# A change to a kernel

A Trainium2 kernel in raw Bass. Each change is traced through the code before it is run; then its result is given, and at the end why.

## The inputs

From the reference program:

~~~python
D_MODEL = 1024
BATCH = 1
SEQ = 256
DEPTH = 2
CHUNK = 64
N_HEADS = 16
N_KV_HEADS = 4
HEAD_DIM = 64
WINDOW = 128
WINDOW_CHUNKS = WINDOW // CHUNK
BAND = WINDOW_CHUNKS * CHUNK
CONV_DIM = 512
CONV_WIDTH = 31
D_FF = 2816
N_EXPERTS = 8
TOP_K = 2
D_FF_EXPERT = 3584
ALPHA = (2.0 * DEPTH) ** 0.25
BETA = (8.0 * DEPTH) ** -0.25
LN_EPS = 1e-5
Q_DIM = N_HEADS * HEAD_DIM
KV_DIM = N_KV_HEADS * HEAD_DIM
IN_DIM = Q_DIM + 2 * KV_DIM + 2 * CONV_DIM + 2 * D_MODEL
N_DENSE = (DEPTH + 1) // 2
N_MOE = DEPTH // 2
MASK_VALUE = -1e30
kernel_name = "hybrid_conformer_swa_sink_moe_trunk"
_drawn_inputs = setup_inputs
def setup_inputs(seed: int = 0) -> dict:
    key = jax.random.key(seed)
    ks = jax.random.split(key, 24)
    f32 = jnp.float32
    D = D_MODEL
    def nrm(k, shape, std):
        return jax.random.normal(k, shape, f32) * std
    x = nrm(ks[0], (BATCH, SEQ, D), 1.0)
    c = nrm(ks[1], (BATCH, D), 1.0)
    w_ada = nrm(ks[2], (DEPTH, D, 6 * D), 0.5 * D ** -0.5)
    gate_offset = jnp.tile(jnp.concatenate([jnp.zeros((2 * D,), f32), jnp.ones((D,), f32)]), 2)
    b_ada = nrm(ks[3], (DEPTH, 6 * D), 0.02) + gate_offset
    col_scale = jnp.concatenate([jnp.ones((Q_DIM + KV_DIM,), f32), jnp.full((KV_DIM,), BETA, f32),
                                 jnp.ones((2 * CONV_DIM + 2 * D,), f32)])
    w_in = nrm(ks[4], (DEPTH, D, IN_DIM), D ** -0.5) * col_scale
    conv_dw_w = nrm(ks[5], (DEPTH, CONV_WIDTH, CONV_DIM), CONV_WIDTH ** -0.5)
    conv_dw_b = nrm(ks[6], (DEPTH, CONV_DIM), 0.02)
    conv_ln_g = 1.0 + nrm(ks[7], (DEPTH, CONV_DIM), 0.02)
    conv_ln_b = nrm(ks[8], (DEPTH, CONV_DIM), 0.02)
    w_conv_out = nrm(ks[9], (DEPTH, CONV_DIM, D), CONV_DIM ** -0.5)
    w_attn_out = nrm(ks[10], (DEPTH, Q_DIM, D), Q_DIM ** -0.5)
    attn_sinks = nrm(ks[11], (DEPTH, N_HEADS), 0.5)
    w_o = nrm(ks[12], (DEPTH, D, D), BETA * D ** -0.5)
    post_ln_g = 1.0 + nrm(ks[13], (DEPTH, 2, D), 0.02)
    post_ln_b = nrm(ks[14], (DEPTH, 2, D), 0.02)
    ffn_w1 = nrm(ks[15], (N_DENSE, D, D_FF), D ** -0.5)
    ffn_w3 = nrm(ks[16], (N_DENSE, D, D_FF), D ** -0.5)
    ffn_w2 = nrm(ks[17], (N_DENSE, D_FF, D), BETA * D_FF ** -0.5)
    moe_router = nrm(ks[18], (N_MOE, D, N_EXPERTS), D ** -0.5)
    moe_w1 = nrm(ks[19], (N_MOE, N_EXPERTS, D, D_FF_EXPERT), D ** -0.5)
    moe_w3 = nrm(ks[20], (N_MOE, N_EXPERTS, D, D_FF_EXPERT), D ** -0.5)
    moe_w2 = nrm(ks[21], (N_MOE, N_EXPERTS, D_FF_EXPERT, D), BETA * D_FF_EXPERT ** -0.5)
    return {"x": x, "c": c, "w_ada": w_ada, "b_ada": b_ada, "w_in": w_in,
            "conv_dw_w": conv_dw_w, "conv_dw_b": conv_dw_b, "conv_ln_g": conv_ln_g, "conv_ln_b": conv_ln_b,
            "w_conv_out": w_conv_out, "w_attn_out": w_attn_out, "attn_sinks": attn_sinks, "w_o": w_o,
            "post_ln_g": post_ln_g, "post_ln_b": post_ln_b,
            "ffn_w1": ffn_w1, "ffn_w3": ffn_w3, "ffn_w2": ffn_w2,
            "moe_router": moe_router, "moe_w1": moe_w1, "moe_w3": moe_w3, "moe_w2": moe_w2}
def setup_inputs(seed=0):
    import zlib
    import numpy as np
    out = dict(_drawn_inputs(seed))
    spreads = {}
    factors = {'conv_dw_b': 4.455, 'conv_ln_g': 8.0, 'conv_ln_b': 5.363, 'attn_sinks': 8.0}
    for name, (base, spread) in spreads.items():
        noise = np.random.default_rng([zlib.crc32(name.encode()), seed]).standard_normal(out[name].shape)
        drawn = base * np.exp(spread * noise) if base else spread * noise
        out[name] = __import__('jax').numpy.asarray(drawn.astype(out[name].dtype))
    for name, factor in factors.items():
        out[name] = (out[name] * factor).astype(out[name].dtype)
    return out
~~~

## The kernel

This version passes the check below. Parts that the changes do not touch are left out, as marked.

~~~python
from contextlib import ExitStack
import concourse.bass as bass
from concourse import mybir
F32 = mybir.dt.float32
F32R = mybir.dt.float32r
I32 = mybir.dt.int32
ALU = mybir.AluOpType
ACT = mybir.ActivationFunctionType
AX = mybir.AxisListType
P = 128
D = 1024
KB = D // P
S = 256
TB = S // P
DEPTH = 2
HEADS, KV_HEADS, HD = 16, 4, 64
GRP = HEADS // KV_HEADS
CHUNK = 64
CONV = 512
CB = CONV // P
TAPS = 31
PAD = TAPS - 1
DFF = 2816
FT = 256
NFT = DFF // FT
# ... lines 26 to 31 left out
FAR = -1e38
SLOTS = 7
# ... lines 34 to 54 stand in the diff
        else:
            out.append(step)
    assert not ada
    return out
def all_steps():
    steps = []
# ... lines 61 to 72 stand in the diff
    load = []
    for kind, l, i in steps:
# ... lines 75 to 81 left out
def trunk(nc, x, c, w_ada, b_ada, w_in, conv_dw_w, conv_dw_b, conv_ln_g, conv_ln_b, w_conv_out,
          w_attn_out, attn_sinks, w_o, post_ln_g, post_ln_b, ffn_w1, ffn_w3, ffn_w2, moe_router,
          moe_w1, moe_w3, moe_w2, out):
    steps = all_steps()
    load = granules(steps)
    ring_no = {g: n for n, g in enumerate(load)}
    split_no = {g: n for n, g in enumerate(g for g in load if g[0] != "ada")}
    ada_no = {g: n for n, g in enumerate(g for g in load if g[0] == "ada")}
    R0, K0 = len(load), len(split_no)
    def landed(n):
        return n % SLOTS, 16 * (n // SLOTS + 1)
    with ExitStack() as ctx:
        def sb(name, shape, dt=F32):
            return ctx.enter_context(nc.sbuf_tensor(name, shape, dt))
        def sem(name):
            return ctx.enter_context(nc.semaphore(name))
        ring = sb("ring", [P, SLOTS, GRAIN])
        w_hi = sb("w_hi", [P, AHEAD, GRAIN], F32R)
        w_lo = sb("w_lo", [P, AHEAD, GRAIN], F32R)
        in_hi = sb("in_hi", [P, KB, S], F32R)
        in_lo = sb("in_lo", [P, KB, S], F32R)
        mid_hi = sb("mid_hi", [P, KB, S], F32R)
        mid_lo = sb("mid_lo", [P, KB, S], F32R)
        x_tok = sb("x_tok", [P, TB, D])
        xn = sb("xn", [P, TB, D])
# ... lines 107 to 114 left out
        ident = sb("ident", [P, P])
        ones = sb("ones", [P, P])
        before = sb("before", [P, P])
# ... lines 118 to 121 left out
        w_router = sb("w_router", [P, KB, E])
# ... lines 123 to 134 stand in the diff
        rs = sb("rs", [P, 2])
# ... lines 136 to 139 left out
        ps = ctx.enter_context(nc.psum_tensor("ps", [P, 8, 512], F32))
# ... lines 141 to 157 left out
        gT = part(2 * KB, S)
        probs = part(8, S)
        pT = part(GRP, 3 * P)
# ... lines 161 to 166 stand in the diff
        at[0] = 0
# ... lines 168 to 198 left out
        router_split = sem("router_split")
        consts = sem("consts")
# ... lines 201 to 207 left out
        wts_used = sem("wts_used")
        ada_used = sem("ada_used")
# ... lines 210 to 219 left out
        zT_hi_ready = sem("zT_hi_ready")
        zT_lo_ready = sem("zT_lo_ready")
        mg_hi_ready = sem("mg_hi_ready")
        mg_lo_ready = sem("mg_lo_ready")
# ... lines 224 to 232 left out
        q_ready = sem("q_ready")
# ... lines 234 to 238 left out
        exp_ready = sem("exp_ready")
        probs_ready = sem("probs_ready")
        probsT_done = sem("probsT_done")
        pT_ready = sem("pT_ready")
        pv_done = sem("pv_done")
        oT_ready = sem("oT_ready")
        convT_done = sem("convT_done")
        cvar_ready = sem("cvar_ready")
        csd_ready = sem("csd_ready")
# ... lines 248 to 253 stand in the diff
        diag_ready = sem("diag_ready")
# ... lines 255 to 258 left out
        stats = sem("stats")
# ... lines 260 to 304 left out
        moe2 = moe_w2.rearrange("a e (kb p) n -> (a e) p kb n", p=P)
# ... lines 306 to 311 stand in the diff
        def _(pe):
            holder = [None] * 8
            turn, size = [0], [8]
# ... lines 315 to 330 left out
            def product(to, stat, stat_at, mov, mov_at, start, stop):
                (sh, sl), (mh, ml) = stat, mov
                nc.tensor.matmul(to, sh[stat_at], mh[mov_at], start=start, stop=False, skip_group_check=True)
                nc.tensor.matmul(to, sh[stat_at], ml[mov_at], start=False, stop=False, skip_group_check=True)
                return nc.tensor.matmul(to, sl[stat_at], mh[mov_at], start=False, stop=stop, skip_group_check=True)
            whole = slice(None)
            layer_in, inner = (in_hi, in_lo), (mid_hi, mid_lo)
            def block(n, k=P):
                return slice(k * n, k * n + k)
# ... lines 340 to 378 left out
                    mm.then_inc(turn_done, 1)
# ... lines 380 to 385 stand in the diff
                    for g in range(2):
                        w = split((kind, l, i, g))
                        for j in range(4):
                            for k in range(4):
                                if j == 0:
                                    input_ready(l, kind, 4 * g + k)
# ... lines 392 to 397 stand in the diff
                bk = take(("kv", l, 0), (kv_ready, 5 * l + 4))
                bv = take(("kv", l, 1), (kv_ready, 5 * l + 5))
                for g in range(2):
                    w = split(("kv", l, 0, g))
                    for j in range(2):
                        for k in range(4):
# ... lines 404 to 406 left out
                            mm = product(ps[:, bv, block(j, S)], layer_in, (whole, 4 * g + k, block(j)),
                                         w, (whole, k, slice(256, 512)), start=first, stop=last)
# ... lines 409 to 416 stand in the diff
                    b = take(("scores", l, g, i), (biased, 16 * l + h + 1))
# ... lines 418 to 422 left out
            def probs_turn(l, g):
                pe.wait_ge(probs_ready, 8 * (4 * l + g + 1))
                for i in range(GRP):
# ... lines 426 to 432 stand in the diff
                b = take(("pv", l, g), (oT_ready, 4 * l + g + 1))
                for i in range(GRP):
                    half, c0 = HD * (i % 2), S * (i // 2)
# ... lines 436 to 448 left out
            def norm_turn(l, _):
                pe.wait_ge(zn_ready, 2 * (l + 1))
                for j in range(2):
                    b = take(("normT", l, j), (zT_ready, 4 * l + 2 * j + 2))
                    for cb in (2 * j, 2 * j + 1):
                        for t in range(TB):
                            mm = nc.tensor.transpose(
                                ps[:, b, S * (cb % 2) + P * t:S * (cb % 2) + P * t + P],
# ... lines 457 to 486 stand in the diff
                for h in range(2):
# ... lines 488 to 502 left out
            def ffn_down(l, f):
# ... lines 504 to 509 left out
                for h in range(2):
                    for t in range(TB):
                        for j in range(2):
# ... lines 513 to 518 stand in the diff
                pe.wait_ge(in_lo_ready, 16)
# ... lines 520 to 622 left out
        def _(act):
# ... lines 624 to 626 left out
            act.wait_ge(consts, 4)
            b = bank_of[("cols", 0)]
            for j, r in enumerate((128, 64, 124, 124)):
                nc.scalar.copy(cols[:, P * j:P * j + r], ps[:, b, P * j:P * j + r]).then_inc(cols_ready, 1)
            act.wait_ge(cols_ready, 4)
            nc.scalar.activation(c_act[:, :], cols[:, C_C:C_C + KB], ACT.Silu).then_inc(c_ready, 1)
            def weights_done(step):
# ... lines 634 to 643 stand in the diff
                nc.scalar.copy(w_hi[:, k % AHEAD, :], ring[:, slot, :]).then_inc(hi_ready, 1)
            def ada(l, i):
                n = 12 * l + i
                act.wait_ge(ada_used, 2 * (n + 1))
                if n:
                    act.wait_ge(ada_cols_done, n)
                nc.scalar.copy(mod_part[:, :], ps[:, bank_of[("ada", l, i)], :]).then_inc(mod_part_ready, 1)
# ... lines 651 to 688 left out
            def gate(l, i):
                weights_done(("gate", l, i))
                for h in range(2):
                    kb = 4 * i + 2 * h
                    nc.scalar.activation(gT[:, kb:kb + 2, :].rearrange("p a b -> p (a b)"),
# ... lines 694 to 709 stand in the diff
                nc.scalar.copy(mid_hi[:, 2 * g:2 * g + 2, :].rearrange("p a b -> p (a b)"),
                               ps[:, bank_of[("pv", l, g)], :]).then_inc(o_hi_ready, 1)
            def conv_turn(l, _):
                for t in range(TB):
                    act.wait_ge(cvar_ready, 2 * l + t + 1)
                    nc.scalar.activation(sd[:, t:t + 1], mv[:, t, 1:2], ACT.Sqrt, bias=epsc[:, 0:1]).then_inc(csd_ready, 1)
            def norm_turn(l, _):
                for j in range(2):
                    act.wait_ge(normT_done, 2 * l + j + 1)
                    for cb in (2 * j, 2 * j + 1):
# ... lines 720 to 731 stand in the diff
                    act.wait_ge(y_gained, 4 * s)
# ... lines 733 to 753 left out
            def ffn_down(l, f):
                if f == NFT - 1:
                    residual(1)
            def router(l, _):
                act.wait_ge(gap_ready, 1)
# ... lines 759 to 777 stand in the diff
                                         bias=shift_c[:, 3, j:j + 1], scale=scale_c[:, 3, j:j + 1]).then_inc(hTi_ready, 1)
# ... lines 779 to 782 left out
            nc.scalar.copy(hTi_hi, hTi).then_inc(hTi_hi_ready, 1)
# ... lines 784 to 817 left out
        def _(dve):
            count = [0]
            def link(ins):
                count[0] += 1
                ins.then_inc(dve_chain, 1)
                dve.wait_ge(dve_chain, count[0])
# ... lines 824 to 834 left out
            def weights_done(step):
                dve.wait_ge(wts_used, used(step))
            split_order = [g for g in load if g[0] != "ada"]
            def low(k):
                slot, _ = landed(R0 + k - K0 if k >= K0 else ring_no[split_order[k]])
                dve.wait_ge(hi_ready, k + 1)
                nc.vector.tensor_tensor(w_lo[:, k % AHEAD, :], ring[:, slot, :], w_hi[:, k % AHEAD, :].bitcast(F32),
                                        ALU.subtract).then_inc(lo_ready, 1)
# ... lines 843 to 848 left out
                            nc.vector.tensor_scalar(hT[:, kb, :], ps[:, bank_of[("turn", s, j)], S * (kb % 2):S * (kb % 2) + S],
                                                    scale_c[:, s, kb:kb + 1], shift_c[:, s, kb:kb + 1],
                                                    ALU.mult, ALU.add).then_inc(hT_dve, 1)
# ... lines 852 to 866 left out
            def taps(l, a, z):
                base = CB * TAPS * l
                for n in range(a, z):
# ... lines 870 to 876 left out
                    else:
                        dve.wait_ge(conv_step, base + n - CB + 1)
                        ins = nc.vector.scalar_tensor_tensor(out=conv[:, cb, :], in0=zp[:, cb, j:j + S], scalar=w,
                                                             in1=conv[:, cb, :], op0=ALU.mult, op1=ALU.add)
# ... lines 881 to 917 stand in the diff
                nc.vector.tensor_tensor(mid_lo[:, v, :].rearrange("p a b -> p (a b)"), ps[:, bank_of[("pv", l, g)], :],
# ... lines 919 to 927 stand in the diff
                    dve.wait_ge(convT_done, 2 * l + t + 1)
                    link(nc.vector.bn_stats(bn[:, t, 0, :], bank))
                    nc.vector.bn_aggr(mv[:, t, :], bn[:, t, 0, :]).then_inc(cvar_ready, 1)
                dve.wait_ge(convT_done, 2 * (l + 1))
                for t in range(TB):
                    dve.wait_ge(csd_ready, 2 * l + t + 1)
                    link(nc.vector.reciprocal(rs[:, t:t + 1], sd[:, t:t + 1]))
# ... lines 935 to 981 stand in the diff
                    nc.vector.bn_aggr(mv[:, t, :], bn[:, t, :, :].rearrange("p a b -> p (a b)")).then_inc(var_ready, 1)
                dve.wait_ge(var_ready, 2 * (s + 1))
                for t in range(TB):
                    dve.wait_ge(sd_ready, 2 * s + t + 1)
                    link(nc.vector.reciprocal(rs[:, t:t + 1], sd[:, t:t + 1]))
# ... lines 987 to 994 stand in the diff
                weights_done(("ffn_up", 0, f))
# ... lines 996 to 998 left out
                nc.vector.tensor_tensor(hid_d[:, f % 2, :], ps[:, bank_of[("ffn_up", f, 1)], :], gated_d[:, f % 2, :],
                                        ALU.mult).then_inc(hid_ready, 1)
                dve.wait_ge(hid_hi_ready, f + 1)
                v = slice(2 * (f % 2), 2 * (f % 2) + 2)
                nc.vector.tensor_tensor(mid_lo[:, v, :].rearrange("p a b -> p (a b)"), hid_d[:, f % 2, :],
                                        mid_hi[:, v, :].bitcast(F32).rearrange("p a b -> p (a b)"),
# ... lines 1005 to 1013 stand in the diff
                pair = lambda n: route[:, n, 0:2]
                wide = lambda n: route[:, n, 0:2].unsqueeze(2).to_broadcast([P, TB, E])
                dve.wait_ge(router_in, 16)
# ... lines 1017 to 1023 stand in the diff
                link(nc.vector.tensor_copy(r(1), lg))
# ... lines 1025 to 1044 left out
            def ranks(l, _):
# ... lines 1046 to 1062 left out
                for m in range(MAX_ITEMS - E):
# ... lines 1064 to 1068 left out
                    for t in range(TB):
# ... lines 1070 to 1072 left out
                                                     None, ALU.add))
                        link(nc.vector.tensor_tensor(route[:, 4, 0:E], pick, route[:, 14, E * t:E * t + E], ALU.mult))
# ... lines 1075 to 1081 stand in the diff
            for kind, l, i in steps:
# ... lines 1083 to 1092 stand in the diff
                for k in mine[:-1]:
# ... lines 1094 to 1105 left out
            def gathered():
                for j in range(4, 8):
                    nc.vector.tensor_scalar(hTi[:, j, :], ps[:, 6, P * (j - 4):P * (j - 4) + P],
                                            scale_c[:, 3, j:j + 1], shift_c[:, 3, j:j + 1],
                                            ALU.mult, ALU.add).then_inc(hTi_ready, 1)
# ... lines 1111 to 1116 stand in the diff
            gathered_low()
            n_items = dve.value_load(items_i[0:1, 0:1], min_val=E, max_val=MAX_ITEMS)
            with dve.Fori(0, n_items) as it:
                def item_low(j):
                    slot = (R0 + j) % SLOTS
                    n = (K0 + j) % AHEAD
                    dve.wait_ge(hi_ready, it * ITEM_GRAINS + (K0 + j + 1))
# ... lines 1124 to 1153 left out
                for n, (h, t) in enumerate(((0, 0), (0, 1), (1, 0), (1, 1))):
                    dve.wait_ge(scatter_done, it * 4 + (n + 2))
                    if n == 0:
# ... lines 1157 to 1163 stand in the diff
            dve.wait_ge(fin_in, 32)
            dve.wait_ge(xn_ready, 8)
            for t in range(TB):
                link(nc.vector.tensor_tensor(xn[:, t, :], xn[:, t, :], fin_g, ALU.mult))
                nc.vector.tensor_tensor(xn[:, t, :], xn[:, t, :], fin_b, ALU.add).then_inc(out_ready, 1)
        @block.gpsimd
        def _(pool):
            count = [0]
            def link(ins):
                count[0] += 1
                ins.then_inc(pool_chain, 1)
                pool.wait_ge(pool_chain, count[0])
# ... lines 1176 to 1178 left out
            nc.gpsimd.memset(ones[:, :], 1.0).then_inc(consts, 1)
            nc.gpsimd.iota(iota_i.rearrange("p (a b) -> p a b", a=TB), pattern=[[P, TB], [-1, S]], base=0,
                           channel_multiplier=1).then_inc(consts, 1)
# ... lines 1182 to 1184 left out
                link(nc.gpsimd.memset(pick4[32 * j:32 * j + 1, :], 1.0))
# ... lines 1186 to 1192 stand in the diff
                l, base = s // 2, 3 * (s % 2)
# ... lines 1194 to 1254 left out
        def _(sp):
# ... lines 1256 to 1266 left out
            for n, g in enumerate(load):
# ... lines 1268 to 1275 left out
                sp.dma_start(cut_in(ring[:, n % SLOTS, :], rows_of(g[0])), source(g)).then_inc(slot_in[n % SLOTS], 16)
            order = [None] * ITEM_GRAINS
            for f in range(NET):
                for g in range(2):
                    order[up_at(f) + g] = (moe1, f, g)
                    order[up_at(f) + 2 + g] = (moe3, f, g)
                    order[down_at(f) + g] = (moe2, f, g)
            def fetch(it, e, j):
                w, f, g = order[j % ITEM_GRAINS]
                sp.wait_ge(lo_ready, it * ITEM_GRAINS + (K0 + j - SLOTS + 1))
                if w is moe2:
                    src = w[bass.ds(e, 1), :, 4 * f + 2 * g:4 * f + 2 * g + 2, :]
                else:
                    src = w[bass.ds(e, 1), :, 4 * g:4 * g + 4, ET * f:ET * f + ET]
                slot = (R0 + j) % SLOTS
                sp.dma_start(cut_in(ring[:, slot, :], 2 if w is moe2 else 4),
                             src.rearrange("a p k n -> (a p) k n")).then_inc(slot_in[slot], 16)
# ... lines 1293 to 1330 left out
~~~

## The check

Each version is built for the chip and then run in the instruction-level simulator with its race detector on. The run must end, and the outputs must be finite and agree with the reference within bounds. A version can fail by a data race, a semaphore race, a deadlock, NaN or inf, wrong values, a read of memory that it has not written, or a refusal by the build. The simulator fills memory that was never written with NaN and refuses most reads of bytes that still belong to an earlier tile.

## Change 1, to the kernel above

~~~diff
--- before.py
+++ after.py
@@ -34,21 +34,21 @@
 GRAIN = 2048
 AHEAD = 3
 ITEM_GRAINS = 6 * NET
-TAPS_STEP = 8
+TAPS_STEP = 9
 MAX_ITEMS = E + 3
 C_BADA, C_LNG, C_LNB, C_C, C_CG, C_CB, C_DWB, C_DW = 0, 96, 128, 160, 168, 176, 184, 256
 def mixing_steps(l):
-    ada = [(0, i) for i in range(4, 12)] if l == 0 else [(1, i) for i in range(9, 12)]
-    main = [("u", l, 0), ("u", l, 1), ("q", l, 0), ("q", l, 1), ("kv", l, 0), ("scores", l, 0),
-            ("gate", l, 0), ("probsT", l, 0), ("pv", l, 0), ("scores", l, 1),
-            ("gate", l, 1), ("probsT", l, 1), ("pv", l, 1), ("scores", l, 2),
-            ("gate", l, 2), ("probsT", l, 2), ("pv", l, 2), ("scores", l, 3),
-            ("gate", l, 3), ("probsT", l, 3), ("pv", l, 3), ("attn_out", l, 0), ("convT", l, 0),
-            ("attn_out", l, 1), ("normT", l, 0), ("gains", 2 * l, 0), ("conv_out", l, 0),
+    ada = [(0, i) for i in range(4, 10)] if l == 0 else [(1, 6), (1, 7)]
+    main = [("u", l, 0), ("u", l, 1), ("kv", l, 0), ("q", l, 0), ("scores", l, 0), ("q", l, 1),
+            ("scores", l, 1), ("probsT", l, 0), ("gate", l, 0), ("pv", l, 0),
+            ("scores", l, 2), ("probsT", l, 1), ("gate", l, 1), ("pv", l, 1),
+            ("scores", l, 3), ("probsT", l, 2), ("gate", l, 2), ("pv", l, 2),
+            ("probsT", l, 3), ("gate", l, 3), ("pv", l, 3), ("convT", l, 0), ("attn_out", l, 0),
+            ("normT", l, 0), ("gains", 2 * l, 0), ("conv_out", l, 0), ("attn_out", l, 1),
             ("w_o", l, 0), ("w_o", l, 1)]
     out = []
     for n, step in enumerate(main):
-        fill = n >= 1 and step[0] in ("u", "q", "kv", "gate") and ada
+        fill = ada and step[0] in ("u", "kv", "q", "gate") and (n >= 2 or l == 0)
         if fill:
             al, ai = ada.pop(0)
             out += [("ada", al, ai), step, ("ada_cols", al, ai)]
@@ -61,12 +61,19 @@
     for i in range(4):
         steps += [("ada", 0, i), ("ada_cols", 0, i)]
     steps += [("turn", 0, 0)] + mixing_steps(0)
-    steps += [("turn", 1, 0), ("ffn_up", 0, 0), ("ffn_up", 0, 1), ("ffn_down", 0, 0)]
+    steps += [("ada", 0, 10), ("ada", 0, 11), ("ada_cols", 0, 10), ("turn", 1, 0), ("ada_cols", 0, 11)]
+    steps += [("ffn_up", 0, 0), ("ffn_up", 0, 1), ("ffn_down", 0, 0)]
     for f in range(2, NFT):
-        steps += [("ada", 1, f - 2), ("ffn_up", 0, f), ("ada_cols", 1, f - 2), ("ffn_down", 0, f - 1)]
+        if f < 6:
+            steps += [("ada", 1, f - 2), ("ffn_up", 0, f), ("ada_cols", 1, f - 2), ("ffn_down", 0, f - 1)]
+        else:
+            steps += [("ffn_up", 0, f), ("ffn_down", 0, f - 1)]
     steps += [("gains", 1, 0), ("ffn_down", 0, NFT - 1)]
-    steps += [("turn", 2, 0)] + mixing_steps(1)
-    steps += [("turn", 3, 0), ("router", 1, 0), ("ranks", 1, 0), ("gains", 3, 0)]
+    steps += [("ada", 1, 4), ("ada", 1, 5), ("ada_cols", 1, 4), ("turn", 2, 0), ("ada_cols", 1, 5)]
+    steps += mixing_steps(1)
+    steps += [("ada", 1, 8), ("ada", 1, 9), ("ada_cols", 1, 8), ("ada_cols", 1, 9), ("turn", 3, 0),
+              ("router", 1, 0), ("ada", 1, 10), ("ada", 1, 11), ("ada_cols", 1, 10), ("ranks", 1, 0),
+              ("ada_cols", 1, 11), ("gains", 3, 0)]
     return steps
 SPLIT_STEPS = ("u", "q", "kv", "gate", "conv_out", "attn_out", "w_o", "ffn_up", "ffn_down")
 def granules(steps):
@@ -123,12 +130,8 @@
         router_hi = sb("router_hi", [P, KB, E], F32R)
         router_lo = sb("router_lo", [P, KB, E], F32R)
         epsc = sb("epsc", [P, 1])
-        st_max = sb("st_max", [P, 8])
-        st_neg = sb("st_neg", [P, 8])
-        st_dsink = sb("st_dsink", [P, 8])
-        st_den = sb("st_den", [P, 8])
-        st_esink = sb("st_esink", [P, 8])
-        st_rden = sb("st_rden", [P, 8])
+        st_max, st_neg, st_dsink, st_den, st_esink, st_rden = (
+            sb(f"st_{name}", [P, 2, 8]) for name in ("max", "neg", "dsink", "den", "esink", "rden"))
         bn = sb("bn", [P, 2, 2, 6])
         mv = sb("mv", [P, 2, 2])
         sd = sb("sd", [P, 2])
@@ -161,6 +164,7 @@
         zn = conv.rearrange("p a b -> p (a b)").rearrange("p (a b) -> p a b", a=TB)
         zT = qT[:, 0:CB, :]
         hT = gT[:, 0:KB, :]
+        probs_of = (probs, xn.rearrange("p t (a b) -> p (t a) b", b=S))
         gains = probs[:, 0:4, :].rearrange("p a b -> p (a b)")
         lnbuf = probs[:, 4:8, :].rearrange("p a b -> p (a b)")
         assert at[0] == 13432
@@ -248,6 +252,10 @@
         zn_ready = sem("zn_ready")
         normT_done = sem("normT_done")
         zT_ready = sem("zT_ready")
+        rden_ready = sem("rden_ready")
+        conv_bank = sem("conv_bank")
+        attn_bank = sem("attn_bank")
+        y_part = sem("y_part")
         gated_conv = sem("gated_conv")
         gated_attn = sem("gated_attn")
         merged = sem("merged")
@@ -306,6 +314,8 @@
         def used(step):
             kind, l, i = step
             return split_no[(kind, l, i, 0 if kind == "ffn_down" else 1)] + 1
+        def merged_at(kb):
+            return (kb + CB) % KB
         bank_of = {}
         block = ctx.enter_context(nc.Block())
         @block.tensor
@@ -380,6 +390,8 @@
             def input_ready(l, kind, kb):
                 if kind == "u":
                     pe.wait_ge(in_lo_ready, 8 * l + kb // 2 + 1)
+                if kind == "attn_out":
+                    pe.wait_ge(oT_ready, 4 * l + kb // 2 + 1)
             def project(kind, freed_by, act=layer_in):
                 def run(l, i):
                     banks = [take((kind, l, i, h), freed_by(l, i, h)) for h in range(2)]
@@ -392,6 +404,8 @@
                                 mm = product(ps[:, banks[j // 2], block(j % 2, S)], w, (whole, k, block(j)),
                                              act, (whole, 4 * g + k),
                                              start=(g == 0 and k == 0 and j % 2 == 0), stop=(g == 1 and k == 3))
+                            if kind == "attn_out" and g == 1 and j == 1:
+                                mm.then_inc(attn_bank, 1)
                         mm.then_inc(wts_used, 1)
                 return run
             def kv(l, _):
@@ -409,8 +423,9 @@
                     mm.then_inc(wts_used, 1)
             def scores(l, g):
                 if g == 0:
-                    pe.wait_ge(q_ready, 4 * (l + 1))
                     pe.wait_ge(kv_ready, 5 * (l + 1))
+                if g % 2 == 0:
+                    pe.wait_ge(q_ready, 4 * l + g + 2)
                 for i in range(GRP):
                     h = GRP * g + i
                     half = HD * (h % 2)
@@ -426,7 +441,7 @@
                     b = take(("probsT", l, g, i), (pT_ready, 16 * l + GRP * g + i + 1))
                     for n, (t, kb) in enumerate(((0, 0), (1, 0), (1, 1))):
                         mm = nc.tensor.transpose(ps[:, b, P * n:P * n + P],
-                                                 probs[:, 2 * i + t, P * kb:P * kb + P], ident[:, :])
+                                                 probs_of[g % 2][:, 2 * i + t, P * kb:P * kb + P], ident[:, :])
                     mm.then_inc(probsT_done, 1)
             def pv(l, g):
                 pe.wait_ge(pT_ready, 16 * l + GRP * (g + 1))
@@ -457,30 +472,32 @@
                                 zn[:, t, P * cb:P * cb + P], ident[:, :])
                     mm.then_inc(normT_done, 1)
             def conv_out(l, _):
-                pe.wait_ge(zT_lo_ready, l + 1)
                 banks = [take(("conv_out", l, j), (gated_conv, 4 * l + j + 1)) for j in range(4)]
                 for g in range(2):
+                    pe.wait_ge(zT_lo_ready, 2 * l + g + 1)
                     w = split(("conv_out", l, 0, g))
                     for j in range(8):
                         for k in range(2):
                             mm = product(ps[:, banks[j // 2], block(j % 2, S)], w, (whole, k, block(j)),
                                          layer_in, (whole, 2 * g + k),
                                          start=(g == 0 and k == 0 and j % 2 == 0), stop=(g == 1 and k == 1))
+                        if g == 1 and j % 2 and j < 7:
+                            mm.then_inc(conv_bank, 1)
                     mm.then_inc(wts_used, 1)
             def attn_out(l, i):
-                if i == 0:
-                    pe.wait_ge(oT_ready, 4 * (l + 1))
                 project("attn_out", lambda l, i, h: (gated_attn, 4 * l + 2 * i + h + 1), inner)(l, i)
             def out_proj(l, i):
-                if i == 0:
-                    pe.wait_ge(mg_lo_ready, 4 * (l + 1))
                 banks = [take(("y", 2 * l, t, i), (y_gained, 8 * l + 2 * i + t + 1)) for t in range(TB)]
                 for g in range(2):
                     w = split(("w_o", l, i, g))
                     for t in range(TB):
                         for k in range(4):
-                            mm = product(ps[:, banks[t], :], inner, (whole, 4 * g + k, block(t)), w, (whole, k),
-                                         start=(g == 0 and k == 0), stop=(g == 1 and k == 3))
+                            if i == 0 and t == 0:
+                                pe.wait_ge(mg_lo_ready, 4 * l + (4 * g + k) // 2 + 1)
+                            mm = product(ps[:, banks[t], :], layer_in, (whole, merged_at(4 * g + k), block(t)),
+                                         w, (whole, k), start=(g == 0 and k == 0), stop=(g == 1 and k == 3))
+                        if g == 1 and t == 0:
+                            mm.then_inc(y_part, 1)
                     mm.then_inc(wts_used, 1)
             def spread_gains(s, _):
                 pe.wait_ge(diag_ready, s + 1)
@@ -513,6 +530,8 @@
                             mm = product(ps[:, 4 + 2 * t + h, :], inner, (whole, 2 * (f % 2) + j, block(t)),
                                          w, (whole, j, block(h, 512)),
                                          start=(f == 0 and j == 0), stop=(f == NFT - 1 and j == 1))
+                        if f == NFT - 1 and (h, t) != (1, 1):
+                            mm.then_inc(y_part, 1)
                 mm.then_inc(wts_used, 1)
             def router(l, _):
                 pe.wait_ge(router_split, 2)
@@ -634,10 +653,7 @@
                 act.wait_ge(wts_used, used(step))
             split_order = [g for g in load if g[0] != "ada"]
             def high(k):
-                if k >= K0:
-                    slot, value = landed(R0 + k - K0)
-                else:
-                    slot, value = landed(ring_no[split_order[k]])
+                slot, value = landed(R0 + k - K0 if k >= K0 else ring_no[split_order[k]])
                 act.wait_ge(slot_in[slot], value)
                 if k >= AHEAD:
                     act.wait_ge(wts_used, k - AHEAD + 1)
@@ -694,16 +710,22 @@
                                          ps[:, bank_of[("gate", l, i, h)], :], ACT.Sigmoid).then_inc(gate_ready, 1)
             def scores(l, g):
                 n = 4 * l + g
+                pr = probs_of[g % 2]
                 act.wait_ge(max_ready, n + 1)
-                nc.scalar.activation(st_esink[:, :], st_dsink[:, :], ACT.Exp).then_inc(exp_ready, 1)
+                nc.scalar.activation(st_esink[:, g % 2, :], st_dsink[:, g % 2, :], ACT.Exp).then_inc(exp_ready, 1)
                 for j in range(8):
-                    nc.scalar.activation(probs[:, j, :], probs[:, j, :], ACT.Exp, bias=st_neg[:, j:j + 1],
-                                         accum_out=st_den[:, j:j + 1]).then_inc(exp_ready, 1)
+                    nc.scalar.activation(pr[:, j, :], pr[:, j, :], ACT.Exp, bias=st_neg[:, g % 2, j:j + 1],
+                                         accum_out=st_den[:, g % 2, j:j + 1]).then_inc(exp_ready, 1)
             def probs_turn(l, g):
+                n = 4 * l + g
+                pr = probs_of[g % 2]
+                act.wait_ge(rden_ready, n + 1)
+                for j in range(8):
+                    nc.scalar.mul(pr[:, j, :], pr[:, j, :], st_rden[:, g % 2, j:j + 1]).then_inc(probs_ready, 1)
                 for i in range(GRP):
-                    act.wait_ge(probsT_done, 16 * l + GRP * g + i + 1)
-                    if i == 0 and 4 * l + g:
-                        act.wait_ge(pv_done, 4 * l + g)
+                    act.wait_ge(probsT_done, 4 * n + i + 1)
+                    if i == 0 and n:
+                        act.wait_ge(pv_done, n)
                     nc.scalar.copy(pT[:, i, :], ps[:, bank_of[("probsT", l, g, i)], 0:3 * P]).then_inc(pT_ready, 1)
             def pv(l, g):
                 act.wait_ge(pv_done, 4 * l + g + 1)
@@ -720,12 +742,18 @@
                         nc.scalar.activation(zT[:, cb, :], ps[:, bank_of[("normT", l, j)], S * (cb % 2):S * (cb % 2) + S],
                                              ACT.Silu, bias=cols[:, C_CB + CB * l + cb:C_CB + CB * l + cb + 1],
                                              scale=cols[:, C_CG + CB * l + cb:C_CG + CB * l + cb + 1]).then_inc(zT_ready, 1)
-                act.wait_ge(zT_ready, 4 * (l + 1))
-                nc.scalar.copy(in_hi[:, 0:CB, :], zT).then_inc(zT_hi_ready, 1)
+                    act.wait_ge(zT_ready, 4 * l + 2 * j + 2)
+                    nc.scalar.copy(in_hi[:, 2 * j:2 * j + 2, :], zT[:, 2 * j:2 * j + 2, :]).then_inc(zT_hi_ready, 1)
+            def merged_high(l, js):
+                for j in js:
+                    act.wait_ge(merged, 4 * l + j + 1)
+                    to = merged_at(2 * j)
+                    nc.scalar.copy(in_hi[:, to:to + 2, :], gT[:, 2 * j:2 * j + 2, :]).then_inc(mg_hi_ready, 1)
             def conv_out(l, _):
-                for j in range(4):
-                    act.wait_ge(merged, 4 * l + j + 1)
-                    nc.scalar.copy(mid_hi[:, 2 * j:2 * j + 2, :], gT[:, 2 * j:2 * j + 2, :]).then_inc(mg_hi_ready, 1)
+                merged_high(l, (0, 1))
+            def attn_out(l, i):
+                if i == 1:
+                    merged_high(l, (2, 3))
             def spread_gains(s, _):
                 act.wait_ge(gains_done, s + 1)
                 if s:
@@ -759,19 +787,21 @@
                 nc.scalar.activation(route[:, 11, 0:2], route[:, 9, 0:2], ACT.Exp).then_inc(gap_exp, 1)
             do = {"ada": ada, "ada_cols": ada_cols, "turn": turn_stream, "u": u, "q": q, "kv": kv,
                   "gate": gate, "scores": scores, "probsT": probs_turn, "pv": pv, "convT": conv_turn,
-                  "normT": norm_turn, "conv_out": conv_out, "gains": spread_gains, "w_o": out_proj,
+                  "normT": norm_turn, "conv_out": conv_out, "attn_out": attn_out, "gains": spread_gains, "w_o": out_proj,
                   "ffn_up": ffn_up, "ffn_down": ffn_down, "router": router}
             for kind, l, i in steps:
                 if kind == "turn" and l == 0:
                     for k in range(AHEAD):
                         high(k)
-                mine = [k for g, k in split_no.items() if g[:3] == (kind, l, i)]
+                mine = [k for g, k in split_no.items() if g[:3] == (kind, l, i) and k + AHEAD < K0]
                 for k in mine[:-1]:
                     high(k + AHEAD)
                 if kind in do:
                     do[kind](l, i)
                 for k in mine[-1:]:
                     high(k + AHEAD)
+            for k in range(K0, K0 + AHEAD):
+                high(k)
             def gathered():
                 for j in range(4):
                     nc.scalar.activation(hTi[:, j, :], ps[:, 5, P * j:P * j + P], ACT.Identity,
@@ -881,37 +911,33 @@
                     ins.then_inc(conv_step, 1)
             def scores(l, g):
                 n = 4 * l + g
+                pr = probs_of[g % 2]
                 if l == 0 and g == 0:
                     dve.wait_ge(sinks_in, 16)
                 for i in range(GRP):
                     h = GRP * g + i
                     dve.wait_ge(scores_done, 16 * l + h + 1)
-                    if i == 0 and n:
-                        dve.wait_ge(probsT_done, 4 * n)
+                    if i == 0 and n >= 2:
+                        dve.wait_ge(probsT_done, 4 * (n - 1))
                     if i == 0 and l and g == 0:
                         dve.wait_ge(x_ready, 4)
                     slope = 2.0 ** (-8.0 * (h + 1) / HEADS)
-                    nc.vector.scalar_tensor_tensor(out=probs[:, 2 * i:2 * i + 2, :].rearrange("p a b -> p (a b)"),
+                    nc.vector.scalar_tensor_tensor(out=pr[:, 2 * i:2 * i + 2, :].rearrange("p a b -> p (a b)"),
                                                    in0=nd, scalar=slope,
                                                    in1=ps[:, bank_of[("scores", l, g, i)], :],
                                                    op0=ALU.mult, op1=ALU.add).then_inc(biased, 1)
                 dve.wait_ge(biased, 4 * (n + 1))
-                if n:
-                    dve.wait_ge(exp_ready, 9 * n)
                 sk = sinks[:, HEADS * l + GRP * g:HEADS * l + GRP * (g + 1)].unsqueeze(2).to_broadcast([P, GRP, TB])
-                by_head = lambda v: v[:, :].rearrange("p (a b) -> p a b", a=GRP)
-                link(nc.vector.tensor_reduce(st_max[:, :], probs, AX.X, ALU.max))
+                by_head = lambda v: v[:, g % 2, :].rearrange("p (a b) -> p a b", a=GRP)
+                link(nc.vector.tensor_reduce(st_max[:, g % 2, :], pr, AX.X, ALU.max))
                 link(nc.vector.tensor_tensor(by_head(st_max), by_head(st_max), sk, ALU.max))
-                link(nc.vector.tensor_scalar(st_neg[:, :], st_max[:, :], -1.0, None, ALU.mult))
+                link(nc.vector.tensor_scalar(st_neg[:, g % 2, :], st_max[:, g % 2, :], -1.0, None, ALU.mult))
                 nc.vector.tensor_tensor(by_head(st_dsink), sk, by_head(st_max), ALU.subtract).then_inc(max_ready, 1)
-            def normalise(l, g):
+            def one_over_sum(l, g):
                 n = 4 * l + g
                 dve.wait_ge(exp_ready, 9 * (n + 1))
-                link(nc.vector.tensor_tensor(st_den[:, :], st_den[:, :], st_esink[:, :], ALU.add))
-                link(nc.vector.reciprocal(st_rden[:, :], st_den[:, :]))
-                for j in range(8):
-                    nc.vector.tensor_scalar(probs[:, j, :], probs[:, j, :], st_rden[:, j:j + 1], None,
-                                            ALU.mult).then_inc(probs_ready, 1)
+                link(nc.vector.tensor_tensor(st_den[:, g % 2, :], st_den[:, g % 2, :], st_esink[:, g % 2, :], ALU.add))
+                nc.vector.reciprocal(st_rden[:, g % 2, :], st_den[:, g % 2, :]).then_inc(rden_ready, 1)
             def pv(l, g):
                 dve.wait_ge(o_hi_ready, 4 * l + g + 1)
                 v = slice(2 * g, 2 * g + 2)
@@ -919,9 +945,11 @@
                                         mid_hi[:, v, :].bitcast(F32).rearrange("p a b -> p (a b)"),
                                         ALU.subtract).then_inc(oT_ready, 1)
             def norm_turn(l, _):
-                dve.wait_ge(zT_hi_ready, l + 1)
-                nc.vector.tensor_tensor(in_lo[:, 0:CB, :], zT, in_hi[:, 0:CB, :].bitcast(F32),
-                                        ALU.subtract).then_inc(zT_lo_ready, 1)
+                for j in range(2):
+                    v = slice(2 * j, 2 * j + 2)
+                    dve.wait_ge(zT_hi_ready, 2 * l + j + 1)
+                    nc.vector.tensor_tensor(in_lo[:, v, :], zT[:, v, :], in_hi[:, v, :].bitcast(F32),
+                                            ALU.subtract).then_inc(zT_lo_ready, 1)
             def conv_turn(l, _):
                 for t in range(TB):
                     bank = ps[:, bank_of[("convT", l, t)], :]
@@ -935,47 +963,61 @@
                     nc.vector.tensor_scalar(zn[:, t, :], ps[:, bank_of[("convT", l, t)], :], mv[:, t, 0:1], rs[:, t:t + 1],
                                             ALU.subtract, ALU.mult).then_inc(zn_ready, 1)
             def attn_out(l, i):
-                weights_done(("attn_out", l, i))
                 if i == 0:
                     dve.wait_ge(gate_ready, 8 * (l + 1))
                 for h in range(2):
+                    if h == 0:
+                        dve.wait_ge(attn_bank, 2 * l + i + 1)
+                    else:
+                        weights_done(("attn_out", l, i))
                     kb = KB + 4 * i + 2 * h
                     v = gT[:, kb:kb + 2, :].rearrange("p a b -> p (a b)")
                     nc.vector.tensor_tensor(v, ps[:, bank_of[("attn_out", l, i, h)], :], v, ALU.mult)\
                         .then_inc(gated_attn, 1)
+                    if i == 1:
+                        merge(l, 2 + h)
+                if i == 1:
+                    merged_low(l, (2, 3))
+            def merge(l, j):
+                dve.wait_ge(gated_attn, 4 * l + j + 1)
+                dve.wait_ge(gated_conv, 4 * l + j + 1)
+                v = gT[:, 2 * j:2 * j + 2, :]
+                nc.vector.tensor_tensor(v, v, gT[:, KB + 2 * j:KB + 2 * j + 2, :], ALU.add).then_inc(merged, 1)
+            def merged_low(l, js):
+                for j in js:
+                    dve.wait_ge(mg_hi_ready, 4 * l + j + 1)
+                    to = merged_at(2 * j)
+                    nc.vector.tensor_tensor(in_lo[:, to:to + 2, :], gT[:, 2 * j:2 * j + 2, :],
+                                            in_hi[:, to:to + 2, :].bitcast(F32), ALU.subtract).then_inc(mg_lo_ready, 1)
             def conv_out(l, _):
-                weights_done(("conv_out", l, 0))
                 for j in range(4):
+                    if j < 3:
+                        dve.wait_ge(conv_bank, 3 * l + j + 1)
+                    else:
+                        weights_done(("conv_out", l, 0))
                     v = gT[:, 2 * j:2 * j + 2, :].rearrange("p a b -> p (a b)")
                     nc.vector.tensor_tensor(v, ps[:, bank_of[("conv_out", l, j)], :], v, ALU.mult)\
                         .then_inc(gated_conv, 1)
-                dve.wait_ge(gated_attn, 4 * (l + 1))
-                for j in range(4):
-                    dve.wait_ge(gated_conv, 4 * l + j + 1)
-                    v = gT[:, 2 * j:2 * j + 2, :]
-                    nc.vector.tensor_tensor(v, v, gT[:, KB + 2 * j:KB + 2 * j + 2, :], ALU.add).then_inc(merged, 1)
-                for j in range(4):
-                    dve.wait_ge(mg_hi_ready, 4 * l + j + 1)
-                    v = slice(2 * j, 2 * j + 2)
-                    nc.vector.tensor_tensor(mid_lo[:, v, :], gT[:, v, :], mid_hi[:, v, :].bitcast(F32),
-                                            ALU.subtract).then_inc(mg_lo_ready, 1)
-            def add_y(s, h):
+                    if j < 2:
+                        merge(l, j)
+                merged_low(l, (0, 1))
+            def add_y(s, h, whole=()):
                 if h == 0:
                     dve.wait_ge(gains_ready, 2 * (s + 1))
                     if s:
                         dve.wait_ge(x_ready, 2 * s)
                 c0 = slice(512 * h, 512 * h + 512)
                 for t in range(TB):
+                    if whole:
+                        dve.wait_ge(*whole[t])
                     y = y_sum[:, t, c0] if s == 3 else ps[:, bank_of[("y", s, t, h)], :]
                     nc.vector.tensor_tensor(xn[:, t, c0], y, gains[:, c0], ALU.mult).then_inc(y_gained, 1)
-                for t in range(TB):
                     dve.wait_ge(y_gained, 4 * s + 2 * h + t + 1)
                     nc.vector.scalar_tensor_tensor(out=x_tok[:, t, c0], in0=x_tok[:, t, c0], scalar=ALPHA,
                                                    in1=xn[:, t, c0], op0=ALU.mult, op1=ALU.add).then_inc(summed, 1)
                 for t in range(TB):
                     dve.wait_ge(summed, 4 * s + 2 * h + t + 1)
-                    ins = nc.vector.bn_stats(bn[:, t, h, :], x_tok[:, t, c0])
-                    ins.then_inc(stats, 1)
+                    nc.vector.bn_stats(bn[:, t, h, :], x_tok[:, t, c0]).then_inc(stats, 1)
             def normalise_x(s):
                 for t in range(TB):
                     dve.wait_ge(stats, 4 * s + 3 + t)
@@ -987,8 +1029,7 @@
                     nc.vector.tensor_scalar(xn[:, t, :], x_tok[:, t, :], mv[:, t, 0:1], rs[:, t:t + 1],
                                             ALU.subtract, ALU.mult).then_inc(xn_ready, 1)
             def out_proj(l, i):
-                weights_done(("w_o", l, i))
-                add_y(2 * l, i)
+                add_y(2 * l, i, ((y_part, 5 * l + i + 1), (wts_used, used(("w_o", l, i)))))
                 if i == 1:
                     normalise_x(2 * l)
             def ffn_up(l, f):
@@ -1005,9 +1046,8 @@
                                         ALU.subtract).then_inc(hid_lo_ready, 1)
             def ffn_down(l, f):
                 if f == NFT - 1:
-                    weights_done(("ffn_down", 0, NFT - 1))
-                    add_y(1, 0)
-                    add_y(1, 1)
+                    add_y(1, 0, ((y_part, 3), (y_part, 4)))
+                    add_y(1, 1, ((y_part, 5), (wts_used, used(("ffn_down", 0, NFT - 1)))))
                     normalise_x(1)
             def router(l, _):
                 r = lambda n: route[:, n, :].rearrange("p (t e) -> p t e", t=TB)
@@ -1017,7 +1057,7 @@
                 link(nc.vector.tensor_copy(router_hi[:, :, :], w_router[:, :, :]))
                 link(nc.vector.tensor_tensor(router_lo[:, :, :], w_router[:, :, :], router_hi[:, :, :].bitcast(F32),
                                              ALU.subtract))
-                nc.vector.memset(st_max[:, :], 0.0).then_inc(router_split, 2)
+                nc.vector.memset(st_max[:, 0, :], 0.0).then_inc(router_split, 2)
                 dve.wait_ge(router_done, 1)
                 dve.wait_ge(consts, 5)
                 lg, rev = ps[:, bank_of[("router", 0)], 0:TB * E].rearrange("p (t e) -> p t e", t=TB), e_rev
@@ -1075,7 +1115,7 @@
                         link(nc.vector.tensor_reduce(item_gate[:, t, E + m:E + m + 1], route[:, 4, 0:E], AX.X, ALU.add))
                 nc.vector.tensor_copy(items_i[:, :], items_f[:, :]).then_inc(items_ready, 1)
                 nc.vector.memset(y_sum, 0.0).then_inc(y_added, 1)
-            do = {"turn": turn_stream, "u": u, "scores": scores, "probsT": normalise, "pv": pv,
+            do = {"turn": turn_stream, "u": u, "scores": scores, "probsT": one_over_sum, "pv": pv,
                   "convT": conv_turn, "normT": norm_turn, "attn_out": attn_out, "conv_out": conv_out,
                   "w_o": out_proj, "ffn_up": ffn_up, "ffn_down": ffn_down, "router": router, "ranks": ranks}
             tap = [0]
@@ -1083,10 +1123,10 @@
                 if kind == "turn" and l == 0:
                     for k in range(AHEAD):
                         low(k)
-                mine = [k for g, k in split_no.items() if g[:3] == (kind, l, i)]
+                mine = [k for g, k in split_no.items() if g[:3] == (kind, l, i) and k + AHEAD < K0]
                 def ahead(k):
                     low(k + AHEAD)
-                    if kind in ("q", "kv", "gate", "attn_out") and (kind, i) != ("attn_out", 1):
+                    if kind in ("kv", "q", "gate"):
                         n = min(tap[0] + TAPS_STEP, CB * TAPS)
                         taps(l, tap[0], n)
                         tap[0] = n
@@ -1111,6 +1151,8 @@
             def gathered_low():
                 nc.vector.tensor_tensor(hTi_lo, hTi, hTi_hi.bitcast(F32), ALU.subtract).then_inc(hTi_lo_ready, 1)
             place(0)
+            for k in range(K0, K0 + AHEAD):
+                low(k)
             dve.wait_ge(gather_done, 1)
             gathered()
             dve.wait_ge(hTi_hi_ready, 1)
@@ -1157,7 +1199,7 @@
                         dve.wait_ge(y_added, it * 4 + 1)
                     y = y_sum[:, t, 512 * h:512 * h + 512]
                     nc.vector.tensor_tensor(y, ps[:, (7, 5, 6, 7)[n], :], y, ALU.add).then_inc(y_added, 1)
-            link(nc.vector.memset(st_max[:, :], 0.0))
+            link(nc.vector.memset(st_max[:, 0, :], 0.0))
             add_y(3, 0)
             add_y(3, 1)
             normalise_x(3)
@@ -1186,7 +1228,7 @@
             link(nc.gpsimd.memset(before[:, :], 1.0))
             link(nc.gpsimd.affine_select(out=before[:, :], in_=before[:, :], compare_op=ALU.is_gt, fill=0.0, base=0,
                                          pattern=[[1, P]], channel_multiplier=-1))
-            nc.gpsimd.memset(st_den[:, :], 0.0).then_inc(consts, 1)
+            nc.gpsimd.memset(st_den[:, :, :], 0.0).then_inc(consts, 1)
             def bias_c(l, i):
                 return cols[:, C_BADA + 48 * l + i * KB:C_BADA + 48 * l + (i + 1) * KB]
             def scales(s):
~~~

### Trace

1. Hunks in order.
- Schedule: `TAPS_STEP` 8 to 9. `mixing_steps` reorders kv, q, scores, probsT, gate, convT, attn_out and conv_out. Ada steps are spread anew, with ada (1,8) to (1,11) now after the last w_o.
- `st_*` become `[P, 2, 8]`. `probs_of` adds `xn` as a second probabilities buffer.
- New semaphores: `rden_ready`, `conv_bank`, `attn_bank`, `y_part`. New helper: `merged_at`.
- PE: finer waits on `oT_ready`, `q_ready`, `zT_lo_ready`, `mg_lo_ready`, and bank-level increments. w_o reads `in_hi/in_lo`.
- ACT: does the probability scaling, splits zT by halves and writes merged data to `in_hi`. `high` for K0.. moves after all steps.
- DVE: matching waits, per-bank evacuation, `low` for K0.. after `place(0)`.
- Pool: a larger `st_den` memset. SP has no hunk.

2. Taps. `kind in ("kv", "q", "gate")` has 2 + 4 + 8 = 14 granules a layer. 14 x 9 = 126, capped at 124 = CB * TAPS. The last call falls in gate 3, before convT. This closes.

3. Second buffer. `xn` is [P, 2, 1024] and becomes [P, 8, 256]. For n=1 there is no reuse wait. For n=2 the wait is `probsT_done` 4, which is group 0 on the same buffer. For n=5 it is 16, covering groups 0 to 3. In layer 1, does anything still read `xn`? `x_ready` 4 is waited for at g=0 on DVE, and scores follow turn 2 on PE. add_y writes `xn` only after `y_part`, later than the last probsT on PE. This closes in the printed lines.

4. Statistics. DVE order is scores 0, scores 1, one_over_sum 0, scores 2. `exp_ready` 9 is met before scores 2 rewrites `st_neg[:, 0]`. ACT waits `rden_ready` 1 before its scores 2 rewrites `st_den[:, 0]`. ACT reads of `st_rden[:, 0]` end before `probs_ready` 8, PE then reaches `probsT_done` 4, and DVE waits for that before one_over_sum 2. The exp results reach the ACT mul through `exp_ready` and `rden_ready`. Row n=7 waits `probsT_done` 24 and `rden_ready` 8. Closed.

5. q and scores. g=0 waits `q_ready` 4l+2 and g=2 waits 4l+4. q 0 holds heads 0 to 7, so groups 0 and 1 are covered, and q 1 precedes scores 1. Closed.

6. Bank signals.
- `conv_bank` rises at j = 1, 3, 5 of g=1: three a layer, against waits 3l+1..3l+3, and the fourth bank uses `weights_done`.
- `attn_bank` rises once per attn_out, waited at 2l+i+1.
- `y_part`: w_o gives 1, 2; ffn_down gives 3, 4, 5; layer 1 gives 6, 7, matching 5l+i+1.

The Trainium skill, in its TensorE page, states that matmuls complete in program order, so each increment covers its bank. The next matmuls write another bank, so no bank collision arises.

7. Merged data in `in_hi`. Merges 0 and 1 go to blocks 4 to 7, unused by conv_out, whose input is blocks 0 to 3. Merges 2 and 3 go to blocks 0 to 3. Are these still read by conv_out? `merge` 2 and 3 come after gated_conv 4 on DVE's queue; that gate waits `weights_done(("conv_out", l, 0))`, and merge 2 is issued after that wait. Closed. w_o waits `mg_lo_ready` 1 to 4 in the order of kb, and `merged_at` gives 4..7, 0..3 on both sides.

8. Ada data and `mod_part`. Layer 0 mixing places 4 to 9 at u, u, kv, q, q, gate; layer 1 places 6, 7 at kv, q. Two adjacent ada steps: ACT at n=11 waits `ada_cols_done` 11, PE runs ada 10, ada 11, ada_cols 10 without needing that ACT copy. No cycle there. The Pool lines that build scales and gains are left out.

9. Ring during the static part. `high(k+3)` needs its ring position minus 7 released. At w_o 1 g1 (position n), four ada granules follow, then ffn_up at n+5, n+6, n+7. Position n+7 needs n, already split. At the start, split 2 is at ring 14 and needs 7, the last granule of ada 3, used before turn 0. For ffn_down 10: four ada, u0 two, u1 at n+7, again n. Closed.

10. Ring at the handover to the experts. After the last w_o granule, `load` ends with ada 8, 9, 10, 11 of layer 1, two granules each by `ada_used, 2 * (n + 1)`. Positions are R0-8, R0-7 for ada 8; R0-6, R0-5 for 9; R0-4, R0-3 for 10; R0-2, R0-1 for 11. The expert load j=0 goes to `slot = (R0 + j) % SLOTS`, the slot of R0-7, the second granule of ada 8. Its only wait inside `fetch` is `sp.wait_ge(lo_ready, it * ITEM_GRAINS + (K0 + j - SLOTS + 1))`, at j=0 `lo_ready` K0-6, and at j=6 K0.

11. Did that wait suffice before? The old layer 1 list put ada 9 to 11 on early mixing steps, and the tail was attn_out, conv_out and w_o, over seven split granules. `lo_ready` K0+j-6 meant precisely that the granule seven places back was split. Now the seven places back are all ada granules, read by PE straight from `ring` and counted by `ada_used`, which `lo_ready` does not count. `lo_ready` reaches K0 when the last w_o granule is split, ahead of that w_o on PE and of ada 8.

12. Could another event order it? SP issues R0-1 after R0-8 is released, which covers ada 8's first granule at most, not R0-7 or later. Routing results would lie after ada 11 on PE, but old ACT ran `high(K0)` inside w_o of layer 1, before the router, so the first expert granules had to be fetched without routing. The loads thus stand early on SP, and the diff leaves SP untouched. The calls of `fetch` are in lines left out; an `ada_used` wait there cannot be excluded, though the former order had no need of one.

13. Consequence. The expert DMA may write a slot whose ada load is unread or even still landing. The Trainium skill, in its DMA page, says that DMAs through the same engine are not ordered and that only the completion semaphore orders them. ACT's deferred `high(K0)` delays the reader of expert data, not the writer. PE reads of R0-7 to R0-1 and the seven DMA writes have no printed edge. `slot_in` would also have two DMAs in flight on one semaphore, a second symptom of the same fault.

14. Deferred splits. `high(K0)` waits `wts_used` K0-2, met by w_o. DVE's `low(K0)` follows `place(0)` and needs `hi_ready` K0+1, which ACT gives after its steps. No cycle is visible.

15. Weighing. The attention, bank and merge changes all close. The one open place is the ring handover, where printed `fetch` guards seven ada slots with a count of split granules. The forecast is a data race on `ring` between the first expert loads and PE's ada reads, subject to the unprinted call site.

Verdict before the run: it fails with a data race (chance of passing: 39 in 100).

### Result

The version failed with a data race.

~~~text
RaceCondition: Single-core race (core 0)
WRITE(ring) without proper synchronization with prior op READ(ring) which is PE instruction #4407, but this WRITE is only synchronized with PE instructions through #4406. The current op is SDMA packets on HWDGE queue of SP (qSPDynamicHW) engines 0,1,2,3,4,5,6,7,8,9,10,11,12,13,14,15 (#149 on engine 0).
Prior Instruction I-4959 :  PE Matmult wait:S[slot_in4]>=304 out=[dt.float32@ps_set+512:[[4096, 32], [1, 512]]] in=[dt.float32@ring_set+8192:[[14336, 128], [1, 512]], dt.float32@c_wide_set+128:[[256, 128], [1, 32]]] start_tensor_calc=False stop_tensor_calc=True tile_size=(128, 32) tile_position=(0, 0) 
Current Instruction I-9376 :  SP DMACopy out=[dt.float32@ring_set+8192:[[14336, 128], [512, 4], [1, 512]], R64[SP_bcreg0_lo:SP_bcreg0_hi]] in=[dt.float32@in_moe_w1_dram_set:R[SP_tmp_9374][[3584, 128], [458752, 4], [1, 512]], R64[SP_bcreg0_lo:SP_bcreg0_hi]] queue=qSPDynamicHW mode=Copy oob_is_err=True cce_op=AluOpType.bypass single_packet=False ant_dge_precooked=True  update:S[slot_in4]+=16
~~~

## Trying a fix

Steps 10 to 13 found this fault. The READ is PE #4407, guarded by `slot_in4` at 304, so ring position 130. With R0 = 137 and SLOTS = 7, that is R0-7 in slot 4. The WRITE is the `moe_w1` load at j = 0. A repair can supply the missing `ada_used` counts.

~~~diff
--- before.py
+++ after.py
@@ -1325,4 +1325,6 @@
             def fetch(it, e, j):
                 w, f, g = order[j % ITEM_GRAINS]
+                if j < SLOTS:
+                    sp.wait_ge(ada_used, len(ada_no) - SLOTS + j + 1)
                 sp.wait_ge(lo_ready, it * ITEM_GRAINS + (K0 + j - SLOTS + 1))
                 if w is moe2:
~~~

The 48 ada granules end the list, so j = 0 to 6 now wait for `ada_used` 42 to 48, each the count of the granule seven places back. Later items meet these counts already. From j = 7 on, `lo_ready` covers the slot. The new risk is a deadlock, should SP issue something in the left-out lines that PE needs before ada 11; all ada loads are issued earlier. A second hidden fault in the deferred splits weighs more. Chance of passing: 77 in 100.

The patched version passed the check.

The run confirms that `ada_used` 42 to 48 closes the handover, and shows no deadlock and no second fault in the deferred splits; nothing was run on a chip. The patch cures the fault and keeps the whole schedule. It gives up only fetching into those slots before PE has read them. "The 48 ada granules end the list" is false: 48 is the total, and only the last eight loads are ada. The lines in which PE raises `ada_used` are left out. That each count stands for the read of one granule is inferred from the printed wait `ada_used, 2 * (n + 1)`, and the passing run agrees with it.

## Why change 1 failed

The deciding rule is that a write must be ordered after another engine's earlier read of the same bytes, through a count that includes that read or through a chain of waits or explicit drains that leads back to it. It comes from the message. In the starting kernel the last seven loads were split granules of `attn_out`, `conv_out` and `w_o`, so `lo_ready` alone was exact. A chip could be harmed too: the Trainium skill says engines synchronise only through semaphores, so expert weights may replace ada weights still unread.

The trace in hindsight. The forecast was right. Steps 10 and 11 decided it, with "which `lo_ready` does not count", and the limit in the message fits step 12's "covers ada 8's first granule at most".

Step 12 left open an `ada_used` wait at the call site of `fetch`. The result settles that no sufficient one stands there. The second symptom in step 13, two DMAs in flight on one `slot_in`, is not named by the message. The patched version orders each of those seven loads behind the ada read, and so behind the earlier landing. Step 5 assumed which heads q 0 holds, from lines left out.

To carry over. When a change reorders the steps that feed a shared ring, recompute what the last SLOTS loads before each handover hold, and check that the next writer of each slot is ordered after its last reader, by a wait on the semaphore that counts that reader or by another wait that can only be met after that read.
